# A change to a kernel

A Trainium2 kernel in raw Bass. Each change is traced through the code before it is run; then its result is given, and at the end why.

## The inputs

From the reference program:

~~~python
D_MODEL = 1024
BATCH = 1
SEQ = 512
DEPTH = 2
HEAD_DIM = 64
MLA_HEADS = 6
MLA_NOPE = 64
MLA_ROPE = 32
MLA_V = 64
MLA_Q_LORA = 256
MLA_KV_LORA = 128
NSA_HEADS = 6
NSA_KV_HEADS = 2
NSA_GROUP = NSA_HEADS // NSA_KV_HEADS
NSA_BRANCHES = 3
CMP_LEN = 32
CMP_STRIDE = 16
CMP_HIDDEN = 128
SEL_LEN = 64
SEL_TOPK = 16
WINDOW = 512
SB_HEADS = 4
D_MIX = MLA_HEADS * MLA_V + NSA_HEADS * HEAD_DIM + SB_HEADS * HEAD_DIM
D_FF = 2816
ROPE_THETA = 500000.0
PARTIAL_ROT = HEAD_DIM // 4
Q_BLOCK = 128
EPS = 1e-6
NEG_INF = -1e30
FORCE_SCORE = 1e4
NSA_KV_W = NSA_KV_HEADS * HEAD_DIM
IN_WIDTHS = (MLA_Q_LORA, MLA_KV_LORA, MLA_ROPE,
             NSA_HEADS * HEAD_DIM,
             NSA_KV_W, NSA_KV_W, NSA_KV_W, NSA_KV_W, NSA_KV_W, NSA_KV_W,
             NSA_HEADS * NSA_BRANCHES,
             SB_HEADS * HEAD_DIM, SB_HEADS * HEAD_DIM, SB_HEADS * HEAD_DIM)
D_IN = sum(IN_WIDTHS)
DEPTH_2 = 1
CHUNK = 128
GM_GROUPS = 8
GM_GROUP_DIM = 64
WINDOW_2 = 128
Q_HEADS = 8
def setup_inputs(seed=0):
    out = dict(first_inputs(seed))
    for name, value in second_inputs(seed + 1).items():
        if name != "x":
            out[name + "_2"] = value
    return out
def setup_inputs(seed=0):
    import zlib
    import numpy as np
    out = dict(_drawn_inputs(seed))
    spreads = {}
    factors = {'mla_q_norm': 5.514,
     'mla_kv_norm': 4.479,
     'nsa_gate_bias': 4.326,
     'nsa_cmp_pos_k': 8.0,
     'ffn2_norm': 2.926,
     'attn_norm_g_2': 3.288,
     'gm_v_norm_g_2': 6.896,
     'gm_b_spatial_2': 6.128,
     'attn_sinks_2': 61.112,
     'ffn_norm_g_2': 2.679,
     'router_group_b_2': 3.308,
     'router_expert_b_2': 32.913}
    for name, (base, spread) in spreads.items():
        noise = np.random.default_rng([zlib.crc32(name.encode()), seed]).standard_normal(out[name].shape)
        drawn = base * np.exp(spread * noise) if base else spread * noise
        out[name] = __import__('jax').numpy.asarray(drawn.astype(out[name].dtype))
    for name, factor in factors.items():
        out[name] = (out[name] * factor).astype(out[name].dtype)
    return out
~~~

## The kernel

This version passes the check below. Parts that the changes do not touch are left out, as marked.

~~~python
from contextlib import ExitStack
import numpy as np
import concourse.bass as bass
from concourse import mybir
ALU = mybir.AluOpType
ACT = mybir.ActivationFunctionType
AX = mybir.AxisListType
F32 = mybir.dt.float32
F32R = mybir.dt.float32r
P = 128
S = 512
D = 1024
# ... lines 13 to 32 left out
def constant_table():
# ... lines 34 to 83 left out
    put("tok_ids", np.stack([tok, tok + S * np.arange(2)[None, :, None]], axis=3).reshape(P, -1) + 1)
# ... lines 85 to 146 left out
NX = 16
# ... lines 148 to 157 left out
def build(nc, a, out):
    with ExitStack() as ctx:
        def sb(name, shape):
            return ctx.enter_context(nc.sbuf_tensor(name, shape, F32))
        def sem(name):
            return ctx.enter_context(nc.semaphore(name))
# ... lines 164 to 188 left out
        probs_T = sb("probs_T", [P, 2, S])
# ... lines 190 to 213 left out
        ids_f = sb("ids_f", [P, 2 * NX])
# ... lines 215 to 221 left out
        slot_ids = ctx.enter_context(nc.sbuf_tensor("slot_ids", [P, NX, 2], mybir.dt.int32))
# ... lines 223 to 262 left out
        ws_n = probs_T[:, :, :].rearrange("p a (b c) -> p (a b) c", c=P)
# ... lines 264 to 271 left out
        y_slot = [probs_T, et]
# ... lines 273 to 277 left out
        sums = probs_T[:, 0, :]
# ... lines 279 to 283 left out
        route_sq = [probs[:, c, :] for c in range(3)] + [probs_T[:, c, :] for c in range(2)]
# ... lines 285 to 346 left out
        acc_full = sem("acc_full")
        acc_free = [sem(f"acc_free{i}") for i in range(2)]
        x_final = sem("x_final")
        squared = sem("squared")
# ... lines 351 to 372 left out
        o_hi_ready = sem("o_hi_ready")
        o_split = sem("o_split")
        out_hi_ready = sem("out_hi_ready")
        out_split = sem("out_split")
        gate_held = sem("gate_held")
        gelu_pre = sem("gelu_pre")
        gelu_exp = sem("gelu_exp")
        hidc_full = sem("hidc_full")
        hidc_ready = sem("hidc_ready")
        s_full = sem("s_full")
        max_ready = sem("max_ready")
        exp_ready = sem("exp_ready")
        p_ready = sem("p_ready")
        t_full = sem("t_full")
        pt_ready = sem("pt_ready")
        pv_done = sem("pv_done")
        z_full = sem("z_full")
        log_ready = sem("log_ready")
        sp_ready = sem("sp_ready")
        suffix_full = sem("suffix_full")
        a_exp = sem("a_exp")
        a_ready = sem("a_ready")
        eps_ready = sem("eps_ready")
        rel_full = sem("rel_full")
        xt_full = sem("xt_full")
        turned = sem("turned")
        g2_pre = sem("g2_pre")
        g2_exp = sem("g2_exp")
        ln_pre = sem("ln_pre")
        ln_rstd = sem("ln_rstd")
        vn_ready = sem("vn_ready")
        ws_loaded = sem("ws_loaded")
        gv_loaded = sem("gv_loaded")
        ws_ready = sem("ws_ready")
        relrow_ready = sem("relrow_ready")
        rel_stored = sem("rel_stored")
        bias_loaded = sem("bias_loaded")
        merged_ready = sem("merged_ready")
        sec_hi_ready = sem("sec_hi_ready")
        sec_split = sem("sec_split")
        swa_free = [sem(f"swa_free{i}") for i in range(2)]
        ab_ready = sem("ab_ready")
        ab_hi_ready = sem("ab_hi_ready")
        ab_split = sem("ab_split")
        merged_hi_ready = sem("merged_hi_ready")
        merged_split = sem("merged_split")
        route_pre = sem("route_pre")
        route_exp = sem("route_exp")
        logit_ready = sem("logit_ready")
        counts_full = sem("counts_full")
        member_ready = sem("member_ready")
        passes_ready = sem("passes_ready")
        htok_full = sem("htok_full")
        htok_ready = sem("htok_ready")
# ... lines 427 to 432 stand in the diff
        xe_hi_ready = sem("xe_hi_ready")
        xe_lo_ready = sem("xe_lo_ready")
        ids_held = sem("ids_held")
        slot_loaded = [sem(f"slot_loaded{q}") for q in range(2)]
        x_loaded_w = {t: [sem(f"x{t}_loaded{j}") for j in range(2)] for t in "gud"}
        x_hi_ready = {t: sem(f"x{t}_hi_ready") for t in "gud"}
        x_lo_ready = {t: sem(f"x{t}_lo_ready") for t in "gud"}
        x_used = {t: sem(f"x{t}_used") for t in "gud"}
        slot_turned = sem("slot_turned")
        mine_hi_ready = sem("mine_hi_ready")
        mine_ready = sem("mine_ready")
        xsig_ready = sem("xsig_ready")
        xhid_ready = sem("xhid_ready")
        xhid_turned = sem("xhid_turned")
        xhid_hi_ready = sem("xhid_hi_ready")
        xhid_split = sem("xhid_split")
        yslot_ready = sem("yslot_ready")
        yslot_stored = [sem(f"yslot_stored{q}") for q in range(2)]
        all_stored = sem("all_stored")
        x_turned = sem("x_turned")
        xtok_ready = sem("xtok_ready")
        y_got_b = [sem(f"y_got{b}") for b in range(TB)]
        gfin_loaded = sem("gfin_loaded")
        fin_pre = sem("fin_pre")
        fin_rstd = sem("fin_rstd")
        y_ready = sem("y_ready")
        y_stored = sem("y_stored")
        def at(l, per_layer, n):
            return l * per_layer + n
        B1, BM, B2 = 0, T_FF, T_FF + T_MIX
        F1, FM, F2 = 0, T_FF, T_FF + T_MIX - NHD
        TG = 4 * NSL
        def full_at(l, base, n):
            return at(l, TLF, base + n + 1)
        def mix_full(l, n):
            return full_at(l, FM, n if n <= T_LIN else n - NHD)
        def free_at(l, base, n):
            return at(l, TL // 2, base // 2 + n // 2 + 1)
        def gu_at(l, base, n):
            return at(l, TG, base + n + 1)
        def slices_at(l, ph, n):
            return at(l, 2 * NSL, ph * NSL + n + 1)
        def dmajor(name, p=P):
            return a[name].rearrange("l (c p) f -> l p c f", p=p)
        w_gate = [dmajor("ffn1_w_gate"), dmajor("ffn2_w_gate")]
        w_up = [dmajor("ffn1_w_up"), dmajor("ffn2_w_up")]
        w_down = [dmajor("ffn1_w_down"), dmajor("ffn2_w_down")]
        w_in, w_out = dmajor("w_in"), dmajor("w_out")
        w_uq, w_ukv = dmajor("mla_w_uq"), dmajor("mla_w_ukv")
        x_tok = a["x"].rearrange("a (b p) d -> p (a b) d", p=P)
        y_tok = out.rearrange("a (b p) d -> p (a b) d", p=P)
        x_in = o_T[:, :, :].rearrange("p a b -> p (a b)").rearrange("p (b d) -> p b d", d=D)
        w_in2, w_out2 = dmajor("w_in_2")[0], dmajor("w_out_2")[0]
        w_pa, w_pb = dmajor("w_proj_a_2")[0], dmajor("w_proj_b_2")[0]
# ... lines 487 to 492 left out
        SECOND = ([("u", 0), ("u", 256), ("q", 0), ("v", 0), ("v", 256), ("q", 256), ("kv", 0)]
                  + [("gate", c) for c in range(0, 2048, 256)]
                  + [("pa", 0), ("pa", 512), ("pb", 0), ("pb", 512)]
                  + [("wo", c) for c in range(0, 1024, 256)])
        SEC_DMAS = [4 if n == "q" else 1 for n, _ in SECOND]
        NSEC = len(SECOND)
        SEC_T = ([("wst", b, None) for b in range(2)]
# ... lines 500 to 505 left out
                 + [("pa", c, 15 + c // 4) for c in range(8)]
                 + [("pb", c, 17 + c // 4) for c in range(8)]
                 + [("wo", c, 19 + c // 2) for c in range(8)]
# ... lines 509 to 511 left out
        T2 = {(n, i): j for j, (n, i, _) in enumerate(SEC_T)}
# ... lines 513 to 516 left out
        def _(sp):
# ... lines 518 to 554 left out
            def ffn(l, ph):
                def load(s, sl, ap):
                    if not isinstance(sl, int) or sl > 0 or ph == 0:
                        sp.wait_ge(w_split[s], slices_at(l, ph, sl))
                    else:
                        sp.wait_ge(acc_full, mix_full(l, W_DONE[s]))
                    sp.dma_start(s3(s, KC, FS) if s < 2 else s3(2, 2, D), ap).then_inc(w_loaded[s], 16)
                def up(sl, par):
                    load(0, sl, w_gate[ph][l][:, :, bass.ds(sl * FS, FS)])
                    load(1, sl, w_up[ph][l][:, :, bass.ds(sl * FS, FS)])
                    if l == 0 and ph == 0 and isinstance(sl, int) and sl == 0:
                        params()
                def down(sl, par, last):
                    load(2, sl, w_down[ph][l][:, bass.ds(sl * 2, 2), :])
                run_slices(sp, NSL, up, down)
            def mix_loads(l):
# ... lines 571 to 573 left out
                for n in range(NLM):
# ... lines 575 to 577 left out
                    else:
                        if n - 3 < N_SPLIT:
                            sp.wait_ge(mix_w_split, at(l, N_SPLIT, n - 2))
                        else:
                            sp.wait_ge(acc_full, mix_full(l, LAST_TICKET[n - 3] + 1))
# ... lines 583 to 636 left out
            for n, (name, c0) in enumerate(SECOND):
# ... lines 638 to 643 left out
                else:
                    sp.wait_ge(acc_full, full_at(L, 0, LAST2[n - 3] + 1))
# ... lines 646 to 651 left out
                elif name in ("pa", "pb"):
                    sp.dma_start(s3(s, 4, 512), (w_pa if name == "pa" else w_pb)[:, :, c0:c0 + 512]
                                 ).then_inc(w_loaded[s], 16)
                elif name == "wo":
# ... lines 656 to 660 left out
            sp.wait_ge(acc_full, full_at(L, 0, T2["wo", KC - 1] + 1))
# ... lines 662 to 705 left out
        L = DEPTH
# ... lines 707 to 765 left out
        def _(pe):
# ... lines 767 to 783 left out
            def slices(l, ph):
# ... lines 785 to 815 left out
                def down(sl, par, last):
# ... lines 817 to 820 left out
                    for c in range(KC):
# ... lines 822 to 828 left out
                        m.then_inc(acc_full, 1)
# ... lines 830 to 862 left out
            def attend(l, per, u0, n_units, info, s_done, fr, fbase, head0):
# ... lines 864 to 878 left out
                def values(n):
# ... lines 880 to 885 left out
                    for j, v in enumerate(u["v"]):
                        m = mm(acc[t % 2][u["out"], u["blk"]], v[0:w, :], probs_T[0:w, n % 2, j * P:(j + 1) * P],
# ... lines 888 to 900 left out
            def mix(l):
# ... lines 902 to 915 left out
                for n, (name, i, ld, who) in enumerate(MIX):
# ... lines 917 to 991 left out
                    m.then_inc(acc_full, 1)
# ... lines 993 to 1018 left out
                def sb_values(h):
# ... lines 1020 to 1025 left out
                    m.then_inc(acc_full, 1)
                def out_first(c):
# ... lines 1028 to 1039 left out
                    m.then_inc(acc_full, 1)
                def out_second(c):
                    ld = Q_LOAD
                    ps = acc_wait(l, BM, OUT_T["q", c])
                    linear(ps, ld % 3, D, c * P, P, o_T[:, 6:8, :], 2).then_inc(acc_full, 1)
# ... lines 1045 to 1072 left out
            pe.sem_inc(acc_full, 1)
# ... lines 1074 to 1125 left out
            def linear2(n, name, i, ld, kcs=range(KC), ready=None):
# ... lines 1127 to 1130 left out
                if kcs[-1] == KC - 1:
                    m.then_inc(acc_full, 1)
            def spatial(i):
                n = T2["sv", i]
# ... lines 1135 to 1144 left out
                m.then_inc(acc_full, 1)
            def sliding_and_gates():
# ... lines 1147 to 1161 left out
                def values(n):
# ... lines 1163 to 1167 left out
                    for j, v in enumerate(u["v"]):
                        m = mm(score[2 + t % 2][u["out"], u["blk"]], v, probs_T[:, n % 2, j * P:(j + 1) * P],
                               start=j == 0, stop=j == len(u["v"]) - 1, skip_group_check=True)
                    m.then_inc(pv_done, 1)
                taken(pe, L, 0, T2["vtok", 0])
                taken(pe, L, 0, T2["k", 0])
                def half_gate(m):
                    g = m // 2
                    linear2(T2["gate", g], "gate", g, 7 + g // 2, range(4 * (m % 2), 4 * (m % 2) + 4))
# ... lines 1177 to 1192 left out
            for n, (name, i, ld) in enumerate(SEC_T):
# ... lines 1194 to 1233 left out
                elif name in ("pa", "pb"):
                    c0 = 0 if name == "pa" else 4
# ... lines 1236 to 1239 left out
                elif name == "wo":
# ... lines 1241 to 1263 left out
                m.then_inc(acc_full, 1)
# ... lines 1265 to 1350 left out
        def _(act):
# ... lines 1352 to 1357 left out
            def split_mix(l, n):
                dmas = NSL + sum(MIX_DMAS[n % 3:n + 1:3])
                act.wait_ge(w_loaded[n % 3], at(l, 16 * SLOT_DMAS[n % 3], 16 * dmas))
                if n >= 2:
                    act.wait_ge(acc_full, mix_full(l, LAST_TICKET[n - 2] + 1))
                w = LOAD_COLS[n]
                fn(mix_w[n % 2][0][:, 0:w], slot[n % 3][:, 0:w], ACT.Copy).then_inc(mix_w_hi_ready, 1)
            def split_second(n):
                s = n % 3
                act.wait_ge(w_loaded[s], 16 * (L * SLOT_DMAS[s] + sum(SEC_DMAS[s:n + 1:3])))
                if n >= 3:
                    act.wait_ge(acc_full, full_at(L, 0, LAST2[n - 2] + 1))
# ... lines 1370 to 1395 left out
            def enter(k, sq, hi, first_gate=None):
                for c in range(KC):
# ... lines 1398 to 1400 left out
                    fn(hi[:, c, :], x_T[:, c, :], ACT.Copy, scale=gains[:, bass.ds(k, 1), c:c + 1][:, 0, :]
# ... lines 1402 to 1408 left out
            def slices(l, ph):
                gub, fb = ph * 2 * NSL, (F1, F2)[ph]
                def step(sl):
# ... lines 1412 to 1416 left out
                    if later:
                        if not isinstance(sl, int) or sl >= 2:
                            act.wait_ge(acc_full, full_at(l, fb, (sl - 1) * KC))
# ... lines 1420 to 1432 left out
            def attend(l, per, u0, n_units, info, fr, fbase, head0, dest, sink):
# ... lines 1434 to 1446 left out
                def evac_turn(n):
# ... lines 1448 to 1452 left out
                    fn(probs_T[0:r, n % 2, 0:w], turn[n % 2][0:r, 0:w], ACT.Copy).then_inc(pt_ready, 1)
# ... lines 1454 to 1472 left out
            def mix(l):
                split_mix(l, 1)
                row_scale(l * 3 + 1)
                for n, (name, i, ld, who) in enumerate(MIX):
                    if who == "act":
                        act.wait_ge(acc_full, mix_full(l, n + 1))
# ... lines 1479 to 1515 left out
                def split_out(j):
                    ld = P_LOAD[j]
                    act.wait_ge(w_loaded[ld % 3], at(l, 16 * SLOT_DMAS[ld % 3], 16 * (NSL + sum(MIX_DMAS[ld % 3:ld + 1:3]))))
                    if j >= 2:
                        act.wait_ge(acc_full, mix_full(l, OUT_T["p", 2 * j - 3] + 1))
# ... lines 1521 to 1533 left out
                def shares(h):
                    act.wait_ge(suffix_full, at(l, SB_HEADS, h + 1))
                    if h >= 2:
                        act.wait_ge(acc_full, mix_full(l, OUT_T["sb", h - 2] + 1))
# ... lines 1538 to 1540 left out
                def sb_out(h):
                    t = OUT_T["sb", h]
                    act.wait_ge(acc_full, mix_full(l, t + 1))
# ... lines 1544 to 1585 left out
            def sliding_and_gates():
# ... lines 1587 to 1595 left out
                def evac_turn(n):
# ... lines 1597 to 1600 left out
                    fn(probs_T[:, n % 2, 0:w], turn[n % 2][:, 0:w], ACT.Copy).then_inc(pt_ready, 1)
# ... lines 1602 to 1608 left out
                def gate_out(g):
                    n = T2["gate", g]
                    act.wait_ge(acc_full, full_at(L, 0, n + 1))
                    if g == 8:
                        taken(act, L, 0, T2["sv", 2])
                        taken(act, L, 0, T2["sv", 3])
                    fn((sig_a if g < 8 else sig_b)[:, g % 8, :], acc[n % 2][:, :], ACT.Tanh, scale=0.5
                       ).then_inc(acc_free[n % 2], 1)
                    if g % 2 == 1:
                        split_second(7 + g // 2 + 2)
                exps(0)
                exps(1)
                for n in range(NSW):
                    if n + 2 < NSW:
                        exps(n + 2)
                    evac_turn(n)
                    if n % 2 == 1:
                        gate_out(n // 2)
                    if n == SV_STEP:
                        for c in range(4):
                            act.wait_ge(ab_ready, 4)
                            fn(ab_hi[c], ab_T[:, c, :], ACT.Copy).then_inc(ab_hi_ready, 1)
                    if n >= 1:
                        head_out(n - 1)
                head_out(NSW - 1)
                act.drain()
                for c in range(4, 8):
                    fn(ab_hi[c], ab_T[:, c, :], ACT.Copy).then_inc(ab_hi_ready, 1)
            TANH_AT = {("q", 0): (0,), ("q", 1): (1,), ("v", 0): (2,), ("v", 1): (3,), ("v", 2): (4, 5), ("v", 3): (6, 7)}
            for n, (name, i, ld) in enumerate(SEC_T):
                if (name, i) == ("gate", 0):
                    sliding_and_gates()
                if name in ("v", "q", "k", "vtok"):
                    act.wait_ge(acc_full, full_at(L, 0, n + 1))
                    ps = acc[n % 2][:, :]
                    if name == "v":
                        b, hf = i % 2, i // 2
                        m = fn(vtok[:, 2 * b:2 * b + 2, hf * 256:(hf + 1) * 256],
                               ps.rearrange("p (a b) -> p a b", b=256), ACT.Copy, scale=0.5)
                    elif name == "q":
                        m = fn(q2[:, i, :], ps, ACT.Copy, scale=HD ** -0.5)
                    elif name == "k":
                        m = fn(k2, ps, ACT.Copy)
                    elif name == "vtok":
                        m = fn(v2.rearrange("p a b -> p (a b)"), ps, ACT.Copy)
                    m.then_inc(acc_free[n % 2], 1)
                if ld is not None and name != "gate" and LAST2[ld] == n and 3 < ld + 2 < NSEC:
                    split_second(ld + 2)
                for j in TANH_AT.get((name, i), ()):
                    gelu_tanh(j)
                if name == "k":
                    act.wait_ge(ssq_full, 3 * L + 2)
                    fn(rstd[:, :], turn[0][:, :], ACT.Ln, scale=1.0 / D, bias=eps[:, :])
                    act.wait_ge(ln_pre, 1)
                    fn(lnst[:, 2, :], lnst[:, 1, :], ACT.Ln, scale=1.0 / 512, bias=eps[:, :])
                    act.drain()
                    fn(rstd[:, :], rstd[:, :], ACT.Exp, scale=-0.5).then_inc(rstd_ready, 1)
                    fn(lnst[:, 3, :], lnst[:, 2, :], ACT.Exp, scale=-0.5).then_inc(ln_rstd, 1)
                if name == "pb":
                    act.wait_ge(merged_ready, i + 1)
# ... lines 1669 to 1674 stand in the diff
                        fn(h_T[:, c, :], x_T[:, c, :], ACT.Copy, scale=gains[:, k, c:c + 1]).then_inc(h_ready, 1)
                    row_scale(k)
                    act.wait_ge(rstd_turned, L + 1)
                    fn(rstd_T[:, :], turn[1][:, :].rearrange("p (b t) -> p b t", t=P)[:, :, 0], ACT.Copy
                       ).then_inc(rstd_T_ready, 1)
                    act.drain()
                    for j in range(2 * TB):
                        act.wait_ge(htok_full, j + 1)
                        fn(h_tok[:, j // 2, (j % 2) * S:(j % 2 + 1) * S], turn[j % 2][:, :], ACT.Copy,
                           scale=rstd_T[:, j // 2:j // 2 + 1]).then_inc(htok_ready, 1)
                        if j % 2 == 1:
                            act.wait_ge(htok_ready, j + 1)
                            act.dma_start(h_dram[(j // 2) * P:(j // 2 + 1) * P, :], h_tok[:, j // 2, :]
                                          ).then_inc(h_stored, 16)
            def split_x(t, n):
                for j in range(2):
                    act.wait_ge(x_loaded_w[t][j], n * 16 + 16)
                    fn(x_hi[t][j][:, :], x_raw[t][j], ACT.Copy).then_inc(x_hi_ready[t], 1)
            def mine_out(n, q):
                act.wait_ge(slot_turned, n + 1)
                for t in range(2):
                    fn(mine_hi[q][:, 4 * t:4 * t + 4, :], turn[t][:, :].rearrange("p (c t) -> p c t", t=P), ACT.Copy
                       ).then_inc(mine_hi_ready, 1)
            def hidden_out(n):
                act.wait_ge(xhid_turned, n + 1)
                fn(xhid_hi[:, :, :], turn[0][:, :].rearrange("p (c t) -> p c t", t=P), ACT.Copy).then_inc(xhid_hi_ready, 1)
            def slots_out(n, q, fresh=False):
                act.wait_ge(x_used["d"], n * 2 + 4)
                if not fresh:
                    act.wait_ge(yslot_stored[q], n * 8 - 8 * q)
                for t in range(2):
                    m = fn(y_slot[q][:, t, :], acc[t][:, :], ACT.Copy)
                m.then_inc(yslot_ready, 1)
            def step(n, q, first=False, last=None, fresh=False):
                if not first:
                    split_x("d", n - 1)
                act.wait_ge(x_used["g"], n * 2 + 4)
                if not first:
                    act.wait_ge(xhid_ready, n)
                fn(sig, score[q][:, :], ACT.Tanh, scale=0.5).then_inc(xsig_ready, 1)
                if not first:
                    hidden_out(n - 1)
                if last is None:
                    split_x("g", n + 1)
                    mine_out(n + 1, 1 - q)
                    split_x("u", n + 1)
                else:
                    for j in range(2):
                        act.wait_ge(xe_loaded[j], last * 16 + 16)
                        fn(x_hi["g"][j][:, :], x_raw["g"][j], ACT.Copy).then_inc(xe_hi_ready, 1)
                if not first:
                    slots_out(n - 1, 1 - q, fresh)
            split_x("g", 0)
            split_x("u", 0)
# ... lines 1729 to 1766 left out
        def _(dve):
# ... lines 1768 to 1782 left out
            def low(l, nth, c):
                hi, lo = mix_h if nth == 1 else (h_hi, h_lo)
                dve.wait_ge(h_hi_ready, at(l, 3 * KC, nth * KC + c + 1))
                V.scalar_tensor_tensor(lo[:, c, :], x_T[:, c, :], gains[:, bass.ds(l * 3 + nth, 1), c:c + 1][:, 0, :],
# ... lines 1787 to 1813 left out
            def slices(l, ph):
# ... lines 1815 to 1842 left out
                def down(sl, last=False, chunks=range(KC)):
                    for c in chunks:
                        dve.wait_ge(acc_full, full_at(l, base, sl * KC + c + 1))
# ... lines 1846 to 1947 left out
            def mix(l):
# ... lines 1949 to 1966 left out
                for n, (name, i, ld, who) in enumerate(MIX):
                    ps = acc[n % 2]
                    if who == "dve":
                        dve.drain()
                        dve.wait_ge(acc_full, mix_full(l, n + 1))
# ... lines 1972 to 1978 left out
                    if name == "gate":
                        V.tensor_tensor(gates[:, :, :], ps[:, 0:72].rearrange("p (b g) -> p b g", g=18),
                                        gbias[:, bass.ds(l, 1), :].broadcast_to([P, TB, 18]), ALU.add
# ... lines 1982 to 1990 left out
                        for c in range(3):
                            m = V.scalar_tensor_tensor(lora[:, c, :], lora[:, c, :],
                                                       lgains[:, bass.ds(l, 1), c:c + 1][:, 0, :],
# ... lines 1994 to 2040 left out
                def add_out(part, c):
                    t = OUT_T[part, c]
                    dve.wait_ge(acc_full, mix_full(l, t + 1))
# ... lines 2044 to 2071 left out
                    dve.drain().then_inc(x_final, 1)
                    if c >= 1:
                        low(l, 2, c - 1)
                    if c in (4, 5):
                        split_weights(l, 1, 0, 0, half=c - 4)
                low(l, 2, KC - 1)
                add_squares(l * 3 + 2, ffn_sq, KC - 1)
            def first_max(x, top, hit, desc, n, best, out_):
                V.tensor_reduce(rx[:, 12, :, top:top + 1], x, AX.X, ALU.max)
                dve.drain()
                V.tensor_tensor(hit, x, rx[:, 12, :, top:top + 1].broadcast_to([P, TB, n]), ALU.is_equal)
                dve.drain()
                V.tensor_tensor(hit, hit, cst(desc).unsqueeze(1).broadcast_to([P, TB, n]), ALU.mult)
                dve.drain()
                V.tensor_reduce(rx[:, 12, :, best:best + 1], hit, AX.X, ALU.max)
                dve.drain()
                V.tensor_tensor(out_, hit, rx[:, 12, :, best:best + 1].broadcast_to([P, TB, n]), ALU.is_equal)
                dve.drain()
            def route(n, ps):
                V.tensor_tensor(lg[:, :, :], ps[:, 0:80].rearrange("p (b g) -> p b g", g=20),
                                rb[:, :].unsqueeze(1).broadcast_to([P, TB, 20]), ALU.add
                                ).then_inc(acc_free[n % 2], 1)
                dve.drain()
                gl = lg[:, :, 0:4]
                first_max(gl, 0, rx[:, 2, :, 0:4], "desc4", 4, 1, rx[:, 3, :, 0:4])
                V.tensor_tensor(rx[:, 0, :, 0:4], gl, rx[:, 12, :, 0:1].broadcast_to([P, TB, 4]), ALU.subtract
                                ).then_inc(route_pre, 1)
                V.tensor_scalar(rx[:, 4, :, 0:4], rx[:, 3, :, 0:4], -NEG, NEG, ALU.mult, ALU.add)
                dve.drain()
                V.tensor_tensor(rx[:, 5, :, :].rearrange("p b (g e) -> p b g e", e=4),
                                lg[:, :, 4:20].rearrange("p b (g e) -> p b g e", e=4),
                                rx[:, 4, :, 0:4].unsqueeze(3).broadcast_to([P, TB, 4, 4]), ALU.add)
                dve.drain()
                first_max(rx[:, 5, :, :], 2, rx[:, 6, :, :], "desc16", 16, 3, rx[:, 7, :, :])
                V.tensor_scalar(rx[:, 8, :, :], rx[:, 7, :, :], NEG, None, ALU.mult)
                dve.drain()
                V.tensor_tensor(rx[:, 8, :, :], rx[:, 8, :, :], rx[:, 5, :, :], ALU.add)
                dve.drain()
                first_max(rx[:, 8, :, :], 4, rx[:, 6, :, :], "desc16", 16, 5, rx[:, 9, :, :])
                V.tensor_tensor(member[:, :, :], rx[:, 7, :, :], rx[:, 9, :, :], ALU.add).then_inc(member_ready, 1)
                V.tensor_tensor(rx[:, 10, :, 0:1], rx[:, 12, :, 4:5], rx[:, 12, :, 2:3], ALU.subtract
                                ).then_inc(route_pre, 1)
                tok = cst("tok_ids").rearrange("p (k b t) -> p k b t", k=2, t=2)
                for k in range(2):
                    V.tensor_tensor(id_vals[:, TB * k:TB * k + TB, :].rearrange("p b (e t) -> p b e t", t=2),
                                    rx[:, 7 + 2 * k, :, :].unsqueeze(3).broadcast_to([P, TB, NX, 2]),
                                    tok[:, k].unsqueeze(2).broadcast_to([P, TB, NX, 2]), ALU.mult)
            def route_weights():
                dve.wait_ge(route_exp, 1)
                V.tensor_reduce(rx[:, 12, :, 6:7], rx[:, 1, :, 0:4], AX.X, ALU.add)
                dve.wait_ge(route_exp, 2)
                V.tensor_scalar(rx[:, 12, :, 7:8], rx[:, 11, :, 0:1], 1.0, None, ALU.add)
                dve.drain()
                V.tensor_tensor(rx[:, 12, :, 7:8], rx[:, 12, :, 7:8], rx[:, 12, :, 6:7], ALU.mult)
                dve.drain()
# ... lines 2127 to 2132 stand in the diff
            V.memset(eps[:, :], EPS).then_inc(eps_ready, 1)
            for c in range(KC):
                dve.wait_ge(xt_full, c + 1)
                V.tensor_copy(x_T[:, c, :], turn[c % 2][:, :]).then_inc(x_final, 1)
                dve.drain()
            for l in range(DEPTH):
                if l == 0:
                    for c in range(KC):
                        low(l, 0, c)
                        if c == 0:
                            split_weights(l, 0, 0, 0)
                else:
                    low(l, 0, KC - 1)
                add_squares(l * 3, ffn_sq, KC - 1)
                slices(l, 0)
                mix(l)
                slices(l, 1)
            def turned_weights(i):
                n = T2["wst", i]
                dve.wait_ge(acc_full, full_at(L, 0, n + 1))
                V.tensor_tensor(ws_T[:, 4 * i:4 * i + 4, :], acc[n % 2][:, :].rearrange("p (g t) -> p g t", t=P),
                                cst("tril").unsqueeze(1).broadcast_to([P, 4, P]), ALU.mult
                                ).then_inc(acc_free[n % 2], 1)
            def evac_u(i):
                n = T2["u", i]
                dve.wait_ge(acc_full, full_at(L, 0, n + 1))
                V.scalar_tensor_tensor(u_T[:, i, :], acc[n % 2][:, :], 0.5, rt[:, :], ALU.mult, ALU.mult
                                       ).then_inc(acc_free[n % 2], 1)
            def norm_both():
                def scaled(chunks):
                    for c in chunks:
                        V.scalar_tensor_tensor(h_T[:, c, :], x_T[:, c, :], g_both[:, 1, c:c + 1],
                                               rt[:, :], ALU.mult, ALU.mult).then_inc(h_ready, 1)
                        if c >= 1:
                            low(c - 1)
                def low(c):
                    dve.drain()
                    dve.wait_ge(h_hi_ready, 3 * KC * L + KC + c + 1)
                    V.tensor_tensor(mix_h[1][:, c, :], h_T[:, c, :], mix_h[0][:, c, :], ALU.subtract).then_inc(h_split, 1)
                def add(cs):
                    out = gated2[0]
                    for c in cs:
                        dve.drain()
                        m = V.tensor_tensor(out, h_T[:, 0, :] if c == 1 else out, h_T[:, c, :], ALU.add)
                    return m
                low_both(KC - 1)
                for i in range(2):
                    turned_weights(i)
                for c in range(1, KC - 1):
                    dve.wait_ge(squared, (3 * L + 1) * KC + c + 1)
                    m = V.tensor_tensor(o_T[:, 0, :], o_T[:, 0, :], o_T[:, c, :], ALU.add)
                    dve.drain()
                m.then_inc(summed, 1)
                split_second(1)
# ... lines 2187 to 2247 left out
            def sliding_and_gates():
# ... lines 2249 to 2275 left out
                for n in range(NSW):
# ... lines 2277 to 2284 left out
                    if n == SV_STEP:
                        for i in range(4):
                            t = T2["sv", i]
                            dve.wait_ge(acc_full, full_at(L, 0, t + 1))
# ... lines 2289 to 2299 left out
            def gelu_at(j):
                taken(dve, L, 0, T2["u", j] if j < 4 else T2["v", 2 + (j - 4) // 2])
# ... lines 2302 to 2306 left out
            for n, (name, i, ld) in enumerate(SEC_T):
                ps = acc[n % 2]
                if (name, i) == ("gate", 0):
                    sliding_and_gates()
                    taken(dve, L, 0, T2["gate", 14])
                    taken(dve, L, 0, T2["gate", 15])
                if name in ("pa", "pb", "wo", "routet"):
                    dve.wait_ge(acc_full, full_at(L, 0, n + 1))
                if name == "pa":
# ... lines 2316 to 2320 left out
                                           ).then_inc(acc_free[n % 2], 1)
                    dve.drain()
                    V.tensor_tensor(sig_a[:, i, :], sig_a[:, i, :], gv, ALU.add).then_inc(merged_ready, 1)
                    if i >= 1:
                        merged_low(i - 1)
                for part, j in GELU2.get((name, i), ()):
                    part(j)
                if (name, i) == ("q", 2):
                    center()
                if ld is not None and name != "gate" and LAST2[ld] == n and 3 < ld + 2 < NSEC:
                    split_second(ld + 2)
                if (name, i) == ("pb", 7):
                    merged_low(7)
                if name == "wo":
                    V.scalar_tensor_tensor(x_T[:, i, :], ps[:, :], 0.5, x_T[:, i, :], ALU.mult, ALU.add
                                           ).then_inc(acc_free[n % 2], 1)
                    dve.drain().then_inc(x_final, 1)
                    if i >= 2:
                        dve.wait_ge(squared, (3 * L + 2) * KC + i)
                        m = V.tensor_tensor(route_sq[0], route_sq[0], route_sq[i - 1], ALU.add)
                        if i == KC - 1:
                            m.then_inc(summed, 1)
                elif name == "route":
                    dve.wait_ge(rstd_ready, 3 * L + 3)
                    dve.wait_ge(acc_full, full_at(L, 0, n + 1))
                    V.tensor_tensor(logit_T, ps[0:20, :], rstd[0:20, :], ALU.mult).then_inc(acc_free[n % 2], 1)
                    dve.drain().then_inc(logit_ready, 1)
                elif name == "routet":
                    route(n, ps)
                elif name == "rank":
                    dve.wait_ge(counts_full, 1)
                    V.tensor_reduce(row_of[:, 0, :], score[3][:, 64:128].rearrange("p (b e) -> p e b", e=16), AX.X, ALU.add)
                    dve.drain()
                    V.tensor_reduce(passes[:, 0:1], row_of[:, 0, :], AX.X, ALU.max)
                    dve.drain()
                    V.tensor_scalar(passes[:, 1:2], passes[:, 0:1], float(P), 1.0, ALU.is_gt, ALU.add)
                    for j in range(2, TB):
                        dve.drain()
                        V.scalar_tensor_tensor(passes[:, 1:2], passes[:, 0:1], float(j * P), passes[:, 1:2],
                                               ALU.is_gt, ALU.add)
                    dve.drain()
                    V.tensor_copy(n_passes[:, :], passes[:, 1:2]).then_inc(passes_ready, 1)
                    dve.wait_ge(acc_full, full_at(L, 0, n + 1))
                    for k in range(2):
                        m = V.tensor_tensor(rx[:, 2 + k, :, :], ps[:, 0:64].rearrange("p (b e) -> p b e", e=16),
                                            rx[:, 7 + 2 * k, :, :], ALU.mult)
                    m.then_inc(acc_free[n % 2], 1)
                    dve.drain()
                    for k in range(2):
                        V.tensor_reduce(rank[:, k, :], rx[:, 2 + k, :, :], AX.X, ALU.add)
                    dve.drain()
            def slot_onehots(ps_):
                for j in range(2 * TB):
                    V.tensor_scalar(onehot[:, j, :], cst("iota"), rank[:, j // TB, j % TB:j % TB + 1], None,
                                    ALU.is_equal).then_inc(onehot_ready, 1)
# ... lines 2376 to 2381 stand in the diff
                dve.drain()
                V.tensor_copy(slot_ids.rearrange("p e t -> p (e t)"), ids_f[:, :]).then_inc(ids_ready, 1)
                V.tensor_scalar(rank[:, :, :], rank[:, :, :], -float(P), None, ALU.add)
            def split_x(t, n, chunks=(0, 1)):
                for j in chunks:
                    dve.wait_ge(x_hi_ready[t], n * 2 + j + 1)
                    V.tensor_tensor(x_lo[t][j][:, :], x_raw[t][j], x_hi[t][j][:, :], ALU.subtract
                                    ).then_inc(x_lo_ready[t], 1)
            def mine_split(n, q):
                for t in range(2):
                    dve.wait_ge(mine_hi_ready, n * 2 + t + 1)
                    m = V.tensor_tensor(mine_lo[q][:, 4 * t:4 * t + 4, :], turn[t][:, :].rearrange("p (c t) -> p c t", t=P),
                                        mine_hi[q][:, 4 * t:4 * t + 4, :], ALU.subtract)
                m.then_inc(mine_ready, 1)
            def hidden_split(n):
                dve.wait_ge(xhid_hi_ready, n + 1)
                V.tensor_tensor(xhid_lo[:, :, :], turn[0][:, :].rearrange("p (c t) -> p c t", t=P), xhid_hi[:, :, :],
                                ALU.subtract).then_inc(xhid_split, 1)
            def step(n, q, first=False, last=None):
                if not first:
                    split_x("d", n - 1)
                    hidden_split(n - 1)
                if last is None:
                    split_x("g", n + 1, (0,))
                    mine_split(n + 1, 1 - q)
                    split_x("g", n + 1, (1,))
                dve.wait_ge(xsig_ready, n + 1)
                V.scalar_tensor_tensor(xhid, sig, 1.0, score[q][:, :], ALU.add, ALU.mult)
                dve.drain()
                dve.wait_ge(x_used["u"], n * 2 + 4)
                V.scalar_tensor_tensor(xhid, xhid, 0.5, score[2 + q][:, :], ALU.mult, ALU.mult).then_inc(xhid_ready, 1)
                if last is None:
                    split_x("u", n + 1)
                else:
                    for j in range(2):
                        dve.wait_ge(xe_hi_ready, last * 2 + j + 1)
                        V.tensor_tensor(x_lo["g"][j][:, :], x_raw["g"][j], x_hi["g"][j][:, :], ALU.subtract
                                        ).then_inc(xe_lo_ready, 1)
            slot_onehots(0)
            split_x("g", 0, (0,))
            slot_numbers(0)
            split_x("g", 0, (1,))
            split_x("u", 0)
            route_weights()
            dve.drain()
            n_p = dve.value_load(n_passes[0:1, 0:1], min_val=1, max_val=TB)
            def x_pass(n0, ps_):
                mine_split(n0, 0)
                step(n0, 0, first=True)
                with dve.Fori(0, NX // 2 - 1) as i:
                    n1 = dve.snap(n0 + i * 2)
                    step(n1 + 1, 1)
                    step(n1 + 2, 0)
                step(n0 + (NX - 1), 1, last=ps_)
                hidden_split(n0 + (NX - 1))
            x_pass(0, 0)
            with dve.If(n_p > 1):
                with dve.Fori(1, n_p) as ps_:
                    n0 = dve.snap(ps_ * NX)
                    slot_onehots(ps_)
                    slot_numbers(ps_)
                    split_x("g", n0)
                    split_x("u", n0)
                    x_pass(n0, ps_)
            def add_experts(b):
                dve.wait_ge(y_got_b[b], 16)
                dve.wait_ge(xtok_ready, 2 * b + 2)
                y = y_got[:, 2 * b, :]
                V.scalar_tensor_tensor(y, y, rx[:, 12, b, 8:9], x_rows[:, b, :], ALU.mult, ALU.add)
                dve.drain()
                V.scalar_tensor_tensor(y, y_got[:, 2 * b + 1, :], rx[:, 12, b, 9:10], y, ALU.mult, ALU.add
                                       ).then_inc(fin_pre, 1)
            def scale_out(b):
                if b % 2 == 0:
                    dve.wait_ge(fin_rstd, b // 2 + 1)
                    V.reciprocal(fin[:, 2, b:b + 2], fin[:, 1, b:b + 2])
                    dve.drain()
                y = y_got[:, 2 * b, :]
                V.scalar_tensor_tensor(y, y, fin[:, 2, b:b + 1], g_fin, ALU.mult, ALU.mult).then_inc(y_ready, 1)
            dve.wait_ge(gfin_loaded, 16)
            for b in range(TB):
                add_experts(b)
            for b in range(TB):
                scale_out(b)
        @block.gpsimd
        def _(pool):
            pool.sem_inc(ids_free, 1)
            pool.wait_ge(relrow_ready, 1)
            pool.wait_ge(acc_full, mix_full(0, T_LIN))
            pool.dma_start(rel_dram, rrow.unsqueeze(1).broadcast_to([8, P, 384])).then_inc(rel_stored, 16)
            pool.wait_ge(rel_stored, 16)
# ... lines 2473 to 2478 stand in the diff
            def gather_slots(e):
                pool.indirect_dma_start(
                    out=slot_in[e % 2], out_offset=None, in_=h_dram,
                    in_offset=bass.IndirectOffsetOnAxis(ap=slot_ids[:, e, 0:1], axis=0),
                    bounds_check=S - 1, oob_is_err=False).then_inc(slot_loaded[e % 2], 16)
            def store_slots(e):
                pool.indirect_dma_start(
                    out=ys_dram, out_offset=bass.IndirectOffsetOnAxis(ap=slot_ids[:, e, 1:2], axis=0),
                    in_=y_slot[e % 2][:, :, :].rearrange("p a b -> p (a b)"), in_offset=None,
                    bounds_check=2 * S - 1, oob_is_err=False).then_inc(yslot_stored[e % 2], 16)
            with pool.Fori(0, n_p) as ps_:
                n0 = pool.snap(ps_ * NX)
                pool.wait_ge(ids_ready, ps_ + 1)
                pool.sem_inc(ids_held, 1)
                gather_slots(0)
                gather_slots(1)
                pool.wait_ge(slot_turned, n0 + 1)
                pool.sem_inc(ids_held, 1)
                gather_slots(2)
                for e in range(NX):
                    if e + 3 < NX:
                        pool.wait_ge(slot_turned, n0 + (e + 2))
                        pool.sem_inc(ids_held, 1)
                        gather_slots(e + 3)
                    pool.wait_ge(yslot_ready, n0 + (e + 2))
                    pool.sem_inc(ids_held, 1)
                    store_slots(e)
                for q in range(2):
                    pool.wait_ge(yslot_stored[q], ps_ * (16 * NX // 2) + 16 * NX // 2)
                    pool.sem_inc(ids_held, 1)
                pool.sem_inc(ids_free, 1)
def kernel(**inputs):
    import concourse.bacc as bacc
    from concourse.bass_utils import run_bass_kernel_spmd as run
    nc = bacc.Bacc("TRN2", target_bir_lowering=False, num_devices=1)
    arrays, args = {}, {}
    tensors = {**inputs, "const": constant_table()}
    for name, value in tensors.items():
        v = np.ascontiguousarray(value)
        arrays[f"in_{name}"] = v
        args[name] = nc.dram_tensor(f"in_{name}", v.shape, mybir.dt.from_np(v.dtype), kind="ExternalInput").ap()
    out = nc.dram_tensor("out", (1, S, D), F32, kind="ExternalOutput").ap()
    build(nc, args, out)
    r = run(nc, [arrays], core_ids=[0])
    return r.results[0]["out"]
~~~

## The check

Each version is built for the chip and then run in the instruction-level simulator with its race detector on. The run must end, and the outputs must be finite and agree with the reference within bounds. A version can fail by a data race, a semaphore race, a deadlock, NaN or inf, wrong values, a read of memory that it has not written, or a refusal by the build. The simulator fills memory that was never written with NaN and refuses most reads of bytes that still belong to an earlier tile. The race detector takes semaphore waits and drains, with what follows from them, as order. Queue order serves between TensorE's matmuls and transposes, except in the row-tile case below; on another engine it does not order a compute instruction's write after an earlier compute instruction's read, whatever the distance. It also counts as data races, when nothing orders them, two engines on one PSUM bank and 32-partition quadrant, reads included; two matmuls from different row tiles of one tiling mode into one bank and quadrant; and two Pool instructions in which different Q7 cores both read or both write the same 16 partitions, the cores being counted from each operand's start partition. A wait on an engine's compute instruction covers its earlier compute instructions. Most reads of SBUF or PSUM bytes last written under another tensor's name are refused, padding included.

## Change 1, to the kernel above

~~~diff
--- before.py
+++ after.py
@@ -427,6 +427,8 @@
         h_stored = sem("h_stored")
         onehot_ready = sem("onehot_ready")
         ids_summed = sem("ids_summed")
+        blank_ready = sem("blank_ready")
+        blank_done = sem("blank_done")
         ids_ready = sem("ids_ready")
         ids_free = sem("ids_free")
         xe_loaded = [sem(f"xe_loaded{j}") for j in range(2)]
@@ -1669,6 +1671,7 @@
                     fn(merged_hi[:, i, :], sig_a[:, i, :], ACT.Copy).then_inc(merged_hi_ready, 1)
                 if name == "route":
                     k = 3 * L + 2
+                    act.wait_ge(blank_done, 16)
                     for c in range(KC):
                         act.wait_ge(x_final, k * KC + c + 1)
                         fn(route_sq[c], x_T[:, c, :], ACT.Square).then_inc(squared, 1)
@@ -2127,6 +2130,9 @@
                 V.reciprocal(rx[:, 12, :, 8:9], rx[:, 12, :, 7:8])
                 dve.drain()
                 V.tensor_tensor(rx[:, 12, :, 9:10], rx[:, 12, :, 8:9], rx[:, 11, :, 0:1], ALU.mult)
+            V.memset(ids_f[:, :], 4.0 * S)
+            dve.drain()
+            V.tensor_copy(slot_ids.rearrange("p e t -> p (e t)"), ids_f[:, :]).then_inc(blank_ready, 1)
             V.memset(eps_sq[:, :], EPS * EPS)
             V.memset(kcmp_T[:, :, :], 0.0)
             V.memset(arena[:, cmp_in[1] + 2 * S:18000], 0.0)
@@ -2376,6 +2382,7 @@
             def slot_numbers(ps_):
                 dve.wait_ge(ids_summed, ps_ + 1)
                 dve.wait_ge(ids_free, ps_ + 1)
+                dve.wait_ge(blank_done, 16)
                 V.tensor_scalar(ids_f[:, :], score[3][:, 0:2 * NX], 0.0, 4.0 * S, ALU.is_equal, ALU.mult)
                 dve.drain()
                 V.scalar_tensor_tensor(ids_f[:, :], score[3][:, 0:2 * NX], -1.0, ids_f[:, :], ALU.add, ALU.add)
@@ -2473,6 +2480,12 @@
             pool.wait_ge(acc_full, full_at(L, 0, T2["u", 1] + 1))
             pool.dma_start(bias_t, bass.AP(rel_dram.tensor, 127, [[383, P], [384 * P, 8], [1, 256]])
                            ).then_inc(bias_loaded, 16)
+            pool.wait_ge(blank_ready, 1)
+            pool.wait_ge(acc_full, full_at(L, 0, T2["pa", 1] + 1))
+            pool.indirect_dma_start(
+                out=probs_T[:, :, :].rearrange("p a b -> p (a b)"), out_offset=None, in_=a["x"].rearrange("a s d -> (a s) d"),
+                in_offset=bass.IndirectOffsetOnAxis(ap=slot_ids[:, 0, 0:1], axis=0),
+                bounds_check=S - 1, oob_is_err=False).then_inc(blank_done, 16)
             pool.wait_ge(passes_ready, 1)
             n_p = pool.value_load(n_passes[0:1, 0:1], min_val=1, max_val=TB)
             pool.wait_ge(h_stored, 16 * TB)
~~~

### Trace

1. The diff, in order.
- Semaphores `blank_ready` and `blank_done` are added.
- ACT, branch "route": `act.wait_ge(blank_done, 16)` goes in front of the squares, which write `route_sq` (index 3 and 4 are `probs_T`).
- DVE start: `ids_f` (64 B short of nothing, 2*NX = 32 fp32 columns) is set to 4.0*S = 2048. A drain follows, then a copy into int32 `slot_ids` with `blank_ready` += 1.
- DVE `slot_numbers`: a wait for `blank_done` >= 16 before `ids_f` and `slot_ids` are rewritten.
- Pool: waits for `blank_ready` and for `acc_full` of ("pa", 1), then an indirect gather from `x` into all of `probs_T`, with `blank_done` += 16.

2. Correction to step 1: `ids_f` is simply [128, 32] fp32, 128 B per partition. It and `slot_ids` [128, 16, 2] are allocated under their own names already, so no SBUF is added. Two more semaphores join the list. The Trainium skill gives 256 per NeuronCore; the printed names stay well below that, and the left-out ones cannot be counted.

3. Is the new gather a legal operand set? The output `probs_T` rearranged to `p (a b)` is [128, 1024] fp32, the shape that `store_slots` already takes from `y_slot[0]`, which is the same tensor. The source `a["x"]`, (1, 512, 1024), becomes [512, 1024], the row shape implied by `h_dram` and its bound S-1. The index is `slot_ids[:, 0, 0:1]`, int32, one per partition, as in `gather_slots`. It is issued from Pool, which is the engine for indirect DMA, and it touches no PSUM. The form is legal.

4. What does it move? Every index is 2048, the bound is 511, and `oob_is_err=False`. Each of the 128 rows is out of range and is skipped without error. `slot_numbers` gives its empty slots 0 - 1 + 2048 = 2047, also above 511, so skipping is how this program uses the flag. The contents of `probs_T` should stay as they were. For ordering, the DMA is still treated below as a write of all 4096 B per partition.

5. Are the indices written before the gather reads them? DVE: `V.memset(ids_f[:, :], 4.0 * S)`, `dve.drain()`, `V.tensor_copy(slot_ids..., ids_f)` with `.then_inc(blank_ready, 1)`. The drain orders the copy's read after the memset. Pool waits `blank_ready` >= 1, and the only increment is that one. 2048.0 converts exactly to int32. All 32 columns are written, so no NaN reaches an index.

6. Who used `probs_T` before the gather? The printed users are the `ws_n` view, `sums`, the attention of the first model, and the sliding attention. In the latter ACT writes `fn(probs_T[:, n % 2, 0:w], turn...)` with `pt_ready`, and PE reads it in `values(n)`, counted by `pv_done`. PE reaches "pa" only after `sliding_and_gates`, so the last `values(NSW-1)` precedes pa 1 in PE order. The skill states that matmuls start and complete in program order, so `acc_full` at `full_at(L, 0, T2["pa", 1] + 1)` covers those reads. Each ACT write precedes a PE matmul that consumes it; PE's wait on `pt_ready` stands in left-out lines, but the matmul depends on it. For `ws_n`, the transposes "wst" stand at the head of `SEC_T`, long before pa 1.

7. Could `sums` be live between pa 1 and "route"? Its uses are left out. The printed second-model sums go elsewhere: `o_T[:, 0, :]` in `norm_both`, `gated2[0]` in `add`, `route_sq[0]` (which is `probs[:, 0, :]`) in the "wo" branch. No printed line between pa 1 and "route" names `sums` or `probs_T`: DVE's "pa" works on `sig_a`, its "pb" on `sig_a`, `gv`, `merged_ready`; ACT's "pb" writes `merged_hi`; "wo" updates `x_T`. Nothing printed supports an overlap.

8. Who uses `probs_T` after the gather? First ACT: for c = 3 and 4, `fn(route_sq[c], x_T[:, c, :], ACT.Square)` writes the two halves. The new wait stands before the whole c loop, so these writes follow the full 16, which the skill says is the only value meaning that all data landed. DVE reads `route_sq[i - 1]` at i = 4 and 5 after `squared` >= (3L+2)*KC + i, which counts ACT's square i - 1; that square follows the wait. Later `y_slot[0]` is written by ACT in `slots_out`, still later in ACT's program. The WAW and RAW cases are closed by these waits.

9. `slot_ids` being rewritten while the DMA reads it: `slot_numbers(0)` now waits `blank_done` >= 16 before both rewrites. Its `ids_f` write follows the early copy's read on DVE with many drains between them (`dve.drain()` in `route`, for instance), so same-engine WAR is ordered. In later passes the threshold stays 16, already met; `ids_free` still guards the reuse against the real gathers.

10. Semaphore race? `blank_done` receives one increment of 16 in total, outside every loop, and nothing clears it in the printed lines. `blank_ready` receives one. No second increment can satisfy either wait.

11. Deadlock? Pool stops at pa 1, after the `bias_t` load is issued, so the sliding attention's bias does not sit behind the new wait. Formerly Pool went straight to `passes_ready`, which comes later ("rank"). ACT's new wait needs pa 1 on PE only. PE reaching pa 1 needs `ab` splits, weight splits and `acc_free`; ACT's part of those precedes its "route" code, and DVE's part precedes "wo". DVE in "wo" waits at i = 2 for `squared` from ACT, and ACT waits for `blank_done`, which by then depends on a finished pa 1. DVE's wait in `slot_numbers` comes later still. The chain is acyclic.

12. Reads of foreign or unwritten bytes: the gather writes under the name `probs_T`, as do `route_sq` and `y_slot[0]`. Both halves of `probs_T` are fully rewritten by the squares before DVE reads them and by `slots_out` before the stores. Skipped rows therefore expose no stale value. Later `gather_slots` waits `ids_ready` >= ps_ + 1, so the 2048 indices cannot be taken for real ones.

13. Weighing: the riskiest new access is the Pool DMA into `probs_T`. It is closed in front by the wait on `acc_full` of pa 1 and behind by `act.wait_ge(blank_done, 16)`. The index buffer is closed by the wait in `slot_numbers`. What remains is a hidden use of `sums` late in the second model, which no printed line shows. The forecast is that the version passes, with unchanged values.

Verdict before the run: it passes the check (chance of passing: 86 in 100).

### Result

The version passed the check.

## Why change 1 passed

A near version failed with a data race:

~~~text
RaceCondition: Single-core race (core 0)
WRITE(probs_T) without proper synchronization with prior op WRITE(probs_T) that updates blank_done to 16, but this WRITE only waited on blank_done >= 0. The prior op is SDMA packets on SWDGE queue 0 (qPoolDynamic) engines 0,1,2,3,4,5,6,7,8,9,10,11,12,13,14,15 (#2 on engine 0).
Prior Instruction I-17187 :  PL DMACopy out=[dt.float32@probs_T_set:[[1024, 128], [1, 1024]]] in=[dt.float32@in_x_set:[[1024, 512], [1, 1024]], dt.int32@slot_ids_set:[[32, 128], [1, 1]], R[Pool_val_511_17185]] queue=qPoolDynamic mode=Copy oob_is_err=False cce_op=AluOpType.bypass single_packet=False ant_dge_precooked=False  update:S[blank_done]+=16
[cut]
~~~

From that version to this one:

~~~diff
--- before.py
+++ after.py
@@ -1672,4 +1672,5 @@
                 if name == "route":
                     k = 3 * L + 2
+                    act.wait_ge(blank_done, 16)
                     for c in range(KC):
                         act.wait_ge(x_final, k * KC + c + 1)
@@ -2481,5 +2482,5 @@
                            ).then_inc(bias_loaded, 16)
             pool.wait_ge(blank_ready, 1)
-            pool.wait_ge(acc_full, full_at(L, 0, T2["wo", 1] + 1))
+            pool.wait_ge(acc_full, full_at(L, 0, T2["pa", 1] + 1))
             pool.indirect_dma_start(
                 out=probs_T[:, :, :].rearrange("p a b -> p (a b)"), out_offset=None, in_=a["x"].rearrange("a s d -> (a s) d"),
~~~

The rule comes from the message and the check: a DMA's write and another engine's write to the same bytes need a semaphore order, and the Pool gather is asynchronous. Its destination is all of `probs_T`, on "SWDGE queue 0 (qPoolDynamic)".

The next printed writers of those bytes are ACT's squares in "route": `route_sq` indices 3 and 4 are the two halves of `probs_T`, and `fn(route_sq[c], x_T[:, c, :], ACT.Square)` writes them. ACT's other wait there, `x_final`, says nothing about the gather. The line that orders the pair is `act.wait_ge(blank_done, 16)`, placed before the c loop; the Trainium skill says that only the full 16 means all data landed.

The near version lacks that line. It also holds the gather until `T2["wo", 1]` instead of `T2["pa", 1]`; that wait only sets when the gather may start and orders no later write after it. Its message names the gather into `probs_T` as the prior op and a later WRITE(probs_T) that "only waited on blank_done >= 0". The later instruction is cut off. It is likely one of those two squares: the later ACT writer, `slots_out`, comes after DVE's `slot_numbers`, which kept its own `dve.wait_ge(blank_done, 16)`.

In front of the gather, `pool.wait_ge(acc_full, full_at(L, 0, T2["pa", 1] + 1))` places it after the sliding attention's matmuls that read `probs_T`.

On a chip. No chip run of this version is shown, and a pass in the simulator leaves that open.

The trace in hindsight. The forecast was right. Step 8 decided it: the wait before the c loop orders squares 3 and 4 after the gather, which is the order the near version lacked. One false figure: step 1's "64 B short of nothing" for `ids_f`; 2*NX = 32 fp32 columns are 128 B per partition, as step 2 then states. The other numbers recount: 2048 against the bound 511, 2047 for an empty slot, `squared` reaching i after square i - 1. Steps 6 and 7 rested partly on left-out lines: PE's `pt_ready` wait, the PE call of `sliding_and_gates`, and the uses of `sums`. The clean run settles those doubts in the simulator. Step 2's semaphore total remained uncounted; the build accepted it.

To carry over. When an indirect gather is added into an SBUF buffer that has aliases, list every later writer and reader of those bytes on each engine, and check that each is ordered after the DMA's completion, as here by a wait, directly or through another engine, for the DMA's full 16; a gather whose rows are all skipped is still tracked as a write of that buffer.
